# A change to a kernel

A Trainium2 kernel in Tile for eight cores. Each change is traced through the code before it is run; then its result is given, and at the end why.

## The inputs

From the reference program:

~~~python
D_MODEL = 1024
BATCH = 1
SEQ = 512
DEPTH = 1
HEAD_DIM = 64
MOBA_HEADS = 8
SB_HEADS = 8
MOBA_WIDTH = MOBA_HEADS * HEAD_DIM
SB_WIDTH = SB_HEADS * HEAD_DIM
MOBA_BLOCK = 256
MOBA_TOPK = 3
MOBA_QCHUNK = 64
SB_QBLOCK = 128
ROPE_THETA = 10000.0
D_FF = 2816
CONV_WIDTH = 3
N_BRANCHES = 2
RMS_EPS = 1e-6
NEG = -1e30
IN_SIZES = (MOBA_WIDTH, MOBA_WIDTH, MOBA_WIDTH, SB_WIDTH, SB_WIDTH, SB_WIDTH, N_BRANCHES * D_MODEL)
IN_COLS = sum(IN_SIZES)
IN_SPLITS = tuple(int(s) for s in np.cumsum(IN_SIZES)[:-1])
kernel_name = "hybrid_moba_stickbreaking_convglu"
_drawn_inputs = setup_float32
def setup_float32(seed: int = 0) -> dict:
    key = jax.random.key(0)
    ks = jax.random.split(key, 14)
    f32 = jnp.float32
    nrm = lambda k, shape, fan: jax.random.normal(k, shape, f32) * (fan ** -0.5)
    return {
        "x": jax.random.normal(ks[0], (BATCH, SEQ, D_MODEL), f32),
        "g_mix": 1.0 + 0.01 * jax.random.normal(ks[1], (DEPTH, D_MODEL), f32),
        "w_in": nrm(ks[2], (DEPTH, D_MODEL, IN_COLS), D_MODEL),
        "b_gate": 0.01 * jax.random.normal(ks[3], (DEPTH, N_BRANCHES * D_MODEL), f32),
        "w_branch_a": nrm(ks[4], (DEPTH, MOBA_WIDTH, D_MODEL), MOBA_WIDTH),
        "w_branch_b": nrm(ks[5], (DEPTH, SB_WIDTH, D_MODEL), SB_WIDTH),
        "w_out": nrm(ks[6], (DEPTH, D_MODEL, D_MODEL), D_MODEL),
        "g_ffn": 1.0 + 0.01 * jax.random.normal(ks[7], (DEPTH, D_MODEL), f32),
        "w_up": nrm(ks[8], (DEPTH, D_MODEL, 2 * D_FF), D_MODEL),
        "conv_w": nrm(ks[9], (DEPTH, CONV_WIDTH, 2 * D_FF), CONV_WIDTH),
        "conv_b": 0.01 * jax.random.normal(ks[10], (DEPTH, 2 * D_FF), f32),
        "w_down": nrm(ks[11], (DEPTH, D_FF, D_MODEL), D_FF),
        "g_final": 1.0 + 0.01 * jax.random.normal(ks[12], (D_MODEL,), f32),
    }
def setup_float32(seed=0):
    import zlib
    import numpy as np
    out = dict(_drawn_inputs(seed))
    spreads = {}
    factors = {'g_mix': 8.0, 'b_gate': 30.934, 'g_ffn': 32.687, 'conv_b': 32.635, 'g_final': 33.324}
    for name, (base, spread) in spreads.items():
        noise = np.random.default_rng([zlib.crc32(name.encode()), seed]).standard_normal(out[name].shape)
        drawn = base * np.exp(spread * noise) if base else spread * noise
        out[name] = __import__('jax').numpy.asarray(drawn.astype(out[name].dtype))
    for name, factor in factors.items():
        out[name] = (out[name] * factor).astype(out[name].dtype)
    return out
def setup_inputs():
    return {k: jnp.asarray(v).astype(jnp.bfloat16) for k, v in setup_float32(0).items()}
~~~

## The kernel

This version passes the check below.

~~~python
import numpy as np
import concourse.bass as bass
from concourse import mybir
BF = mybir.dt.bfloat16
F32 = mybir.dt.float32
F32R = mybir.dt.float32r
ACT = mybir.ActivationFunctionType
OP = mybir.AluOpType
AX = mybir.AxisListType
ENG = mybir.EngineType
NEG = -1e30
C8 = ("core_a", "core_b", "hbm")
CHT = [(0, 128), (128, 128), (256, 96)]
def input_shard_spec():
    return {
        "w_branch_a": (None, None, C8),
        "w_branch_b": (None, None, C8),
        "w_out": (None, None, C8),
        "w_down": (None, C8, None),
    }
def _tables():
    i = np.arange(128)
    ident = np.eye(128)
    mask_qk = np.where(i[None, :] > i[:, None], NEG, 0.0)
    mask_kq = np.where(i[None, :] < i[:, None], NEG, 0.0)
    mask_b = np.where(i[None, :] <= i[:, None], NEG, 0.0)
    tri = np.where(i[:, None] >= i[None, :], -8.0, 0.0)
    comb = (i[:, None] % 32 == i[None, :] % 32).astype(np.float64)
    sel = np.zeros((128, 2, 32))
    for t in range(2):
        sel[i, t, t * 16 + i % 16] = 1.0
    tab = np.concatenate([ident, mask_qk, mask_kq, mask_b, tri, comb, sel.reshape(128, 64)], 1)
    pos = np.arange(512, dtype=np.float32)
    inv = (np.float32(10000.0) ** (-np.arange(32, dtype=np.float32) / np.float32(32))).astype(np.float32)
    ang = pos[:, None] * inv[None, :]
    rope = np.concatenate([np.cos(ang), np.sin(ang)], 1).astype(np.float32)
    rope = rope.reshape(4, 128, 64).transpose(1, 0, 2).reshape(128, 256)
    return tab, np.ascontiguousarray(rope)
def kernel(tc, ins, outs):
    import ml_dtypes
    nc = tc.nc
    G = [list(range(8))]
    x_d = ins["x"][0]
    w_in = ins["w_in"][0]
    w_up = ins["w_up"][0]
    tab_np, rope_np = _tables()
    id_d = nc.inline_tensor(tab_np[:, 0:128].astype(ml_dtypes.bfloat16))
    tab_d = nc.inline_tensor(tab_np[:, 128:].astype(ml_dtypes.bfloat16))
    rope_d = nc.inline_tensor(rope_np)
    with tc.sbuf_pool(name="sb", bufs=1) as sb, tc.sbuf_pool(name="wk", bufs=2) as wk, tc.psum_pool(name="ps", bufs=8) as ps:
        def bank(shape=(128, 512), dt=F32, name="bk"):
            return ps.tile(list(shape), dt, tag="bank", name=name)
        x_sb = sb.tile([128, 4, 1024], BF, name="x_sb")
        identb_t = sb.tile([128, 128], BF, name="identb")
        identb = identb_t[:]
        stg1 = sb.tile([8, 128], BF, name="stg1")
        rope = sb.tile([128, 4, 2, 32], F32, name="rope")
        tab = sb.tile([128, 5, 128], BF, name="tab")
        selb = sb.tile([128, 2, 32], BF, name="selb")
        nc.scalar.dma_start(out=identb, in_=id_d[:, :])
        nc.scalar.dma_start(out=stg1[:], in_=ins["g_mix"][0].rearrange("(k p) -> k p", p=128))
        nc.sync.dma_start(out=x_sb[:, 0, :], in_=x_d[0:128, :])
        nc.sync.dma_start(out=x_sb[:, 1, :], in_=x_d[128:256, :])
        pid = nc.sync.partition_id()
        pid_v = nc.vector.partition_id()
        pid_p = nc.gpsimd.partition_id()
        wq = sb.tile([128, 8, 6, 64], BF, name="wq")
        w_qkv = w_in[:, 0:3072].rearrange("(k p) (s c) -> p k s c", p=128, c=512)
        def load_wq(k):
            nc.sync.dma_start(out=wq[:, k, :, :], in_=w_qkv[:, k, :, bass.ds(pid * 64, 64)])
        for k in range(2):
            load_wq(k)
        nc.sync.dma_start(out=x_sb[:, 2, :], in_=x_d[256:384, :])
        for k in range(2, 4):
            load_wq(k)
        nc.sync.dma_start(out=x_sb[:, 3, :], in_=x_d[384:512, :])
        for k in range(4, 8):
            load_wq(k)
        nc.scalar.dma_start(out=rope[:].rearrange("p a b c -> p (a b c)"), in_=rope_d[:, :])
        nc.scalar.dma_start(out=tab[:].rearrange("p a b -> p (a b)"), in_=tab_d[:, 0:640])
        nc.scalar.dma_start(out=selb[:].rearrange("p a b -> p (a b)"), in_=tab_d[:, 640:704])
        wg = sb.tile([128, 8, 2, 128], BF, name="wg")
        for i in range(2):
            nc.sync.dma_start(
                out=wg[:, :, i, :],
                in_=w_in[:, bass.ds(pid * 128 + 3072 + i * 1024, 128)].rearrange("(k p) c -> p k c", p=128),
            )
        stg = sb.tile([64, 128], BF, name="stg")
        nc.gpsimd.memset(stg[:], 0.0)
        cw2 = ins["conv_w"][0].rearrange("i (v c) -> i v c", v=2)
        cb2 = ins["conv_b"][0].rearrange("(v c) -> v c", v=2)
        nc.gpsimd.dma_start(out=stg[0:8, :], in_=ins["g_ffn"][0].rearrange("(k p) -> k p", p=128))
        nc.gpsimd.dma_start(out=stg[8:10, :], in_=ins["b_gate"][0].rearrange("(i d) -> i d", i=2)[:, bass.ds(pid_p * 128, 128)])
        for i in range(3):
            nc.gpsimd.dma_start(out=stg[10 + 4 * i:14 + 4 * i, :], in_=cw2[i][:, bass.ds(pid_p * 352, 256)].rearrange("v (j p) -> v j p", p=128))
        nc.gpsimd.dma_start(out=stg[22:28, 0:96], in_=cw2[:, :, bass.ds(pid_p * 352 + 256, 96)])
        nc.gpsimd.dma_start(out=stg[28:32, :], in_=cb2[:, bass.ds(pid_p * 352, 256)].rearrange("v (j p) -> v j p", p=128))
        nc.gpsimd.dma_start(out=stg[32:34, 0:96], in_=cb2[:, bass.ds(pid_p * 352 + 256, 96)])
        wab = sb.tile([128, 8, 128], BF, name="wab")
        nc.sync.dma_start(out=wab[0:64], in_=ins["w_branch_a"][0].rearrange("(r p) c -> p r c", p=64))
        nc.sync.dma_start(out=wab[64:128], in_=ins["w_branch_b"][0].rearrange("(r p) c -> p r c", p=64))
        wo = sb.tile([128, 8, 128], BF, name="wo")
        nc.sync.dma_start(out=wo[:], in_=ins["w_out"][0].rearrange("(k p) c -> p k c", p=128))
        wu = sb.tile([128, 8, 2, 352], BF, name="wu")
        wu_d = w_up.rearrange("(k p) (v c) -> p k v c", p=128, v=2)
        for k2 in range(0, 8, 2):
            for gv in range(2):
                nc.sync.dma_start(out=wu[:, k2:k2 + 2, gv, :], in_=wu_d[:, k2:k2 + 2, gv, bass.ds(pid * 352, 352)])
        wd = sb.tile([128, 3, 1024], BF, name="wd")
        nc.sync.dma_start(out=wd[:, 0:2, :], in_=ins["w_down"][0][0:256, :].rearrange("(j p) d -> p j d", p=128))
        nc.sync.dma_start(out=wd[0:96, 2, :], in_=ins["w_down"][0][256:352, :])
        gfin = sb.tile([128, 256], BF, name="gfin")
        for dq in range(4):
            nc.sync.dma_start(out=gfin[32 * dq:32 * dq + 32, :], in_=ins["g_final"][dq * 256:(dq + 1) * 256].unsqueeze(0).broadcast_to([32, 256]))
        onesb_t = sb.tile([128, 128], BF, name="onesb")
        onesb = onesb_t[:]
        nc.gpsimd.memset(onesb, 1.0)
        mhalf = sb.tile([128, 4], F32, name="mhalf")
        nc.gpsimd.memset(mhalf[:], -0.5)
        identf_t = sb.tile([128, 128], F32, name="identf")
        identf = identf_t[:]
        nc.gpsimd.tensor_copy(identf, identb)
        mqk, mkq, mb, comb_b = tab[:, 0, :], tab[:, 1, :], tab[:, 2, :], tab[:, 4, :]
        def rsqrt(out, in_, scale):
            p, n = out.shape
            nc.gpsimd.tensor_scalar(out, in_, scale, 1e-6, op0=OP.mult, op1=OP.add)
            nc.gpsimd.tensor_tensor(out, out, mhalf[0:p, 0:n], op=OP.pow)
        qAz = sb.tile([128, 512], F32R, name="qAz")
        qBz = sb.tile([128, 512], F32R, name="qBz")
        kTr = sb.tile([128, 512], F32R, name="kTr")
        zf = sb.tile([128, 512], F32, name="zf")
        nc.gpsimd.memset(zf[:], 0.0)
        nc.gpsimd.tensor_copy(qAz[64:128, :], zf[64:128, :])
        nc.gpsimd.tensor_copy(qBz[0:64, :], zf[0:64, :])
        vA = sb.tile([128, 4, 65], BF, name="vA")
        vB = sb.tile([128, 4, 128], BF, name="vB")
        nc.gpsimd.memset(vA[:, :, 64:65], 1.0)
        nc.gpsimd.memset(vB[:, :, 0:64], 0.0)
        pv1 = bank((128, 8), BF, name="pv1")
        nc.tensor.transpose(pv1[:], stg1[:], identb[0:8, 0:8])
        gmixt = sb.tile([128, 8], F32, name="gmixt")
        nc.vector.tensor_copy(gmixt[:], pv1[:])
        gmix = lambda k: gmixt[:, k:k + 1]
        ss = sb.tile([128, 4], F32, name="ss")
        rstd = sb.tile([128, 4], F32, name="rstd")
        xT = sb.tile([128, 8, 512], BF, name="xT")
        whi = sb.tile([128, 8, 384], BF, name="whi")
        wlo = sb.tile([128, 8, 128], BF, name="wlo")
        def x_tile(t):
            pt = bank((128, 8, 128), BF, name="pt")
            for k in range(8):
                nc.tensor.transpose(pt[:, k, :], x_sb[:, t, k * 128:(k + 1) * 128], identb)
            nc.vector.tensor_copy(xT[:, 0:4, t * 128:(t + 1) * 128], pt[:, 0:4, :])
            nc.scalar.copy(xT[:, 4:8, t * 128:(t + 1) * 128], pt[:, 4:8, :])
        def x_sq(t):
            junk = wk.tile([128, 1024], BF, name="junk", tag="gs")
            nc.scalar.activation(junk[:], x_sb[:, t, :], ACT.Square, scale=1.0 / 32.0, accum_out=ss[:, t:t + 1])
        def w_scale(k):
            w = wq[:, k].rearrange("p s c -> p (s c)")
            nc.vector.tensor_scalar_mul(whi[:, k, :], w, gmix(k))
            nc.vector.scalar_tensor_tensor(wlo[:, k, :], w[:, 0:128], gmix(k), whi[:, k, 0:128], op0=OP.mult, op1=OP.subtract)
        pp = {}
        def proj(ts_, k):
            for t in ts_:
                if k == 0:
                    pp[t] = bank(name=f"pp{t}")
                xt = xT[:, k, t * 128:(t + 1) * 128]
                nc.tensor.matmul(pp[t][:, 0:384], xt, whi[:, k, :], start=(k == 0), stop=False)
                nc.tensor.matmul(pp[t][:, 0:128], xt, wlo[:, k, :], start=False, stop=(k == 7))
        x_tile(0)
        x_sq(0)
        w_scale(0)
        x_tile(1)
        x_sq(1)
        for k in range(8):
            if k < 7:
                w_scale(k + 1)
            proj((0, 1), k)
            if k in (2, 4):
                x_tile(1 + k // 2)
                x_sq(1 + k // 2)
        rsqrt(rstd[:], ss[:], 1.0)
        ropes = sb.tile([128, 4, 2, 32], F32, name="ropes")
        for t in range(4):
            nc.vector.tensor_scalar_mul(ropes[:, t], rope[:, t], rstd[:, t:t + 1])
        trir_t = sb.tile([128, 3, 128], F32R, name="trir")
        trir, fullr, onesr = trir_t[:, 0, :], trir_t[:, 1, :], trir_t[:, 2, :]
        qk = sb.tile([128, 4, 2, 2, 64], F32, name="qk")
        def rope_tile(t):
            p_ = pp[t]
            pa = p_[:, 0:128].rearrange("p (a h d) -> p a h d", a=2, h=2)
            t1 = wk.tile([128, 2, 2, 32], F32, name="t1")
            t2 = wk.tile([128, 2, 2, 32], F32, name="t2")
            c_ = ropes[:, t, 0, :]
            s_ = ropes[:, t, 1, :].unsqueeze(1).broadcast_to([128, 2, 32])
            nc.vector.tensor_mul(t1[:].rearrange("p a h d -> p (a h) d"), p_[:, 0:128].rearrange("p (a d) -> p a d", a=4), c_.unsqueeze(1).broadcast_to([128, 4, 32]))
            nc.vector.scalar_tensor_tensor(t2[:, :, 0, :], pa[:, :, 1, :], -1.0, s_, op0=OP.mult, op1=OP.mult)
            nc.vector.tensor_mul(t2[:, :, 1, :], pa[:, :, 0, :], s_)
            nc.vector.tensor_add(qk[:, t, :, 0, :], t1[:].rearrange("p a h d -> p a (h d)"), t2[:].rearrange("p a h d -> p a (h d)"))
            nc.scalar.activation(qk[:, t, :, 1, :], p_[:, 192:320].rearrange("p (a d) -> p a d", a=2), ACT.Copy, scale=rstd[:, t:t + 1])
            nc.scalar.activation(vA[:, t, 0:64], p_[:, 128:192], ACT.Copy, scale=rstd[:, t:t + 1])
            nc.scalar.activation(vB[:, t, 64:128], p_[:, 320:384], ACT.Copy, scale=rstd[:, t:t + 1])
        def qk_transpose(h):
            pqk = bank((128, 2, 256), F32, name="pqk")
            for j in range(2):
                for a in range(2):
                    nc.tensor.transpose(pqk[:, a, j * 128:(j + 1) * 128], qk[:, 2 * h + j, a].rearrange("p b d -> p (b d)"), identf)
            hs = slice(h * 256, h * 256 + 256)
            nc.vector.tensor_copy(kTr[:, hs], pqk[:, 1, :])
            nc.scalar.copy(qBz[64:128, hs], pqk[64:128, 0, :])
            nc.vector.tensor_copy(qAz[0:64, hs], pqk[0:64, 0, :])
        rope_tile(0)
        rope_tile(1)
        for k in range(5):
            proj((2, 3), k)
        qk_transpose(0)
        for k in range(5, 8):
            proj((2, 3), k)
        nc.gpsimd.tensor_copy(trir, tab[:, 3, :])
        nc.gpsimd.tensor_scalar(fullr, onesb, -8.0, None, op0=OP.mult)
        nc.gpsimd.tensor_copy(onesr, onesb)
        yT = [sb.tile([128, 256], BF, name=f"yT{h}") for h in range(2)]
        yall = [sb.tile([128, 8, 256], BF, name=f"yall{h}") for h in range(2)]
        mg = [sb.tile([128, 256], BF, name=f"mg{h}") for h in range(2)]
        mall = [sb.tile([128, 8, 256], BF, name=f"mall{h}") for h in range(2)]
        x2 = [sb.tile([128, 256], BF, name=f"x2_{h}") for h in range(2)]
        x2all = [sb.tile([128, 8, 256], BF, name=f"x2all{h}") for h in range(2)]
        sp2 = [sb.tile([128, 2], F32, name=f"sp2_{h}") for h in range(2)]
        sp2all = [sb.tile([128, 8, 2], F32, name=f"sp2all{h}") for h in range(2)]
        part = [sb.tile([128, 1024], BF, name=f"part{t}") for t in range(4)]
        recv = [sb.tile([128, 1024], BF, name=f"recv{t}") for t in range(4)]
        fin = [sb.tile([128, 256], BF, name=f"fin{h}") for h in range(2)]
        finall = [sb.tile([128, 8, 256], BF, name=f"finall{h}") for h in range(2)]
        shared = [a[:] for l in (yall, mall, x2all, sp2all, recv, finall) for a in l]
        cctx = tc.collective(replica_groups=G, shared_outs=shared, sems=14)
        cc = cctx.__enter__()
        sems = list(cc.sems)
        def gather(dst, src):
            sem = sems.pop(0)
            inc = cc.remote_dma_broadcast_einops(dst, src, remote_sem=sem, repeat="R p f -> S p R f")
            cc.wait_inc(sem, inc, acquire=[dst])
        def a2a(dst, src):
            sem = sems.pop(0)
            inc = cc.remote_dma_broadcast_einops(dst, src, remote_sem=sem, rearrange="R (S p) f -> S (R p) f", sizes={"S": 8, "R": 8})
            cc.wait_inc(sem, inc, acquire=[dst])
        def zblocks(h):
            res = []
            for b0 in range(0, 2 * h + 2, 2):
                pz = bank(name="pz")
                c = 0
                blk = []
                for kt in (b0, b0 + 1):
                    q0 = max(kt * 128, h * 256)
                    w = (h + 1) * 256 - q0
                    blk.append((kt, c, q0, w))
                    c += w
                res.append((pz, blk, c))
            return res
        def scores(pz, kt, c, q0, w, q_, mask, stop):
            nc.tensor.matmul(pz[:, c:c + w], kTr[:, kt * 128:(kt + 1) * 128], q_[:, q0:q0 + w], start=(c == 0), stop=False, skip_group_check=True)
            if q0 == kt * 128:
                nc.tensor.matmul(pz[:, c:c + 128], identb, mask, start=False, stop=stop, skip_group_check=True)
        spl, zb = {}, {}
        def sb_scores(h):
            zb[h] = zblocks(h)
            for (pz, blk, n) in zb[h]:
                for (kt, c, q0, w) in blk:
                    scores(pz, kt, c, q0, w, qBz, mb, True)
                s_ = sb.tile([128, 512], F32R, name=f"sp{h}_{blk[0][0]}")
                nc.scalar.activation(s_[:, 0:n], pz[:, 0:n], ACT.Softplus, scale=0.125)
                for (kt, c, q0, w) in blk:
                    spl[h, kt] = (s_, c, q0, w)
        def moba_max(h):
            m = wk.tile([128, 2], F32, name="m")
            dg = wk.tile([128, 2, 128], BF, name="dg")
            for j in range(2):
                qt = 2 * h + j
                pS = bank(name="pS")
                n = (qt + 1) * 128
                nc.tensor.matmul(pS[:, 0:n], qAz[:, qt * 128:(qt + 1) * 128], kTr[:, 0:n], start=True, stop=False, skip_group_check=True)
                nc.tensor.matmul(pS[:, n - 128:n], identb, mqk, start=False, stop=True, skip_group_check=True)
                nc.vector.tensor_reduce(m[:, j:j + 1], pS[:, 0:n], axis=AX.X, op=OP.max, negate=True)
                nc.vector.tensor_scalar_mul(dg[:, j, :], identb, m[:, j:j + 1])
            return dg
        def moba_exp(h, dg):
            res = []
            for (pz, blk, n) in zblocks(h):
                for (kt, c, q0, w) in blk:
                    scores(pz, kt, c, q0, w, qAz, mkq, False)
                    o = (q0 - h * 256) // 128
                    nc.tensor.matmul(pz[:, c:c + w], onesb, dg[:, o:2, :].rearrange("p a b -> p (a b)"), start=False, stop=True, skip_group_check=True)
                pT = wk.tile([128, 512], BF, name="pT", bufs=3)
                nc.scalar.activation(pT[:, 0:n], pz[:, 0:n], ACT.Exp, scale=0.125)
                res.append((pT, blk))
            return res
        def moba_pv(h, pts):
            pyA = bank((128, 2, 65), name="pyA")
            rs = wk.tile([128, 2], F32, name="rs")
            yq = wk.tile([128, 2, 64], BF, name="yq")
            for j in range(2):
                qt = 2 * h + j
                for pT, blk in pts:
                    for (kt, c, q0, w) in blk:
                        o = c + qt * 128 - q0
                        if kt <= qt:
                            nc.tensor.matmul(pyA[:, j, :], pT[:, o:o + 128], vA[:, kt, :], start=(kt == 0), stop=(kt == qt))
            nc.vector.reciprocal(rs[:], pyA[:, :, 64])
            for j in range(2):
                nc.vector.tensor_scalar_mul(yq[:, j, :], pyA[:, j, 0:64], rs[:, j:j + 1])
            return yq
        def moba_out(h, yq):
            pyT = bank((64, 256), BF, name="pyT")
            for j in range(2):
                nc.tensor.transpose(pyT[:, j * 128:(j + 1) * 128], yq[:, j, :], identb)
            nc.vector.tensor_copy(yT[h][0:64, :], pyT[:])
        def sb_exp(h):
            res = []
            for (pz, blk, n) in zb[h]:
                for (kt, c, q0, w) in blk:
                    for kt2 in range(kt, 2 * h + 2):
                        s_, c2, q2, w2 = spl[h, kt2]
                        qs = max(q2, q0)
                        nc.tensor.matmul(pz[:, c + qs - q0:c + w], trir if kt2 == kt else fullr, s_[:, c2 + qs - q2:c2 + w2], start=False, stop=(kt2 == 2 * h + 1), skip_group_check=True)
                aT = wk.tile([128, 512], BF, name="aT", bufs=3)
                nc.scalar.activation(aT[:, 0:n], pz[:, 0:n], ACT.Exp, scale=0.125)
                res.append((aT, blk))
            return res
        def sb_pv(h, ats):
            pyB = bank(name="pyB")
            first = True
            for aT, blk in ats:
                for (kt, c, q0, w) in blk:
                    o = q0 - h * 256
                    nc.tensor.matmul(pyB[:, o:256], vB[:, kt, :], aT[:, c:c + w], start=first, stop=(kt == 2 * h + 1), skip_group_check=True)
                    first = False
            nc.scalar.copy(yT[h][64:128, :], pyB[64:128, 0:256])
        rbc = sb.tile([128, 512], F32, name="rbc")
        tg = sb.tile([128, 2, 512], F32, name="tg")
        bhalf = sb.tile([128, 2], F32, name="bhalf")
        vec = sb.tile([128, 64], F32, name="vec")
        diag = sb.tile([128, 4, 128], F32R, name="diag")
        def gate_prep():
            pv = bank((128, 64), BF, name="pv")
            nc.tensor.transpose(pv[:], stg[:], identb[0:64, 0:64])
            nc.vector.tensor_copy(vec[:], pv[:])
            nc.vector.tensor_scalar_mul(bhalf[:], vec[:, 8:10], 0.5)
            pbc = bank(name="pbc")
            for t in range(4):
                nc.vector.tensor_scalar_mul(diag[:, t, :], identf, rstd[:, t:t + 1])
                nc.tensor.matmul(pbc[:, t * 128:(t + 1) * 128], onesr, diag[:, t, :], start=True, stop=True)
            nc.scalar.copy(rbc[:], pbc[:])
        def gate_w(ks):
            for k in ks:
                nc.vector.tensor_scalar_mul(wg[:, k], wg[:, k], gmix(k))
        gs_l = {}
        def gate_mm(i):
            pg = bank(name="pg")
            for k in range(8):
                nc.tensor.matmul(pg[:], wg[:, k, i, :], xT[:, k, :], start=(k == 0), stop=(k == 7))
            gs_l[i] = wk.tile([128, 512], F32, name="gs", tag="gs")
            nc.vector.tensor_mul(gs_l[i][:], pg[:], rbc[:])
        def gate_tanh(i):
            nc.scalar.activation(tg[:, i, :], gs_l[i][:], ACT.Tanh, bias=bhalf[:, i:i + 1], scale=0.5)
        sb_scores(0)
        dg0 = moba_max(0)
        gate_prep()
        rope_tile(2)
        rope_tile(3)
        gate_w(range(8))
        pA0 = moba_exp(0, dg0)
        aB0 = sb_exp(0)
        qk_transpose(1)
        gate_mm(0)
        yq0 = moba_pv(0, pA0)
        sb_pv(0, aB0)
        sb_scores(1)
        moba_out(0, yq0)
        gather(yall[0][:], yT[0][:])
        dg1 = moba_max(1)
        gate_mm(1)
        pA1 = moba_exp(1, dg1)
        aB1 = sb_exp(1)
        gate_tanh(0)
        gate_tanh(1)
        yq1 = moba_pv(1, pA1)
        sb_pv(1, aB1)
        moba_out(1, yq1)
        gather(yall[1][:], yT[1][:])
        gffn = lambda k: vec[:, k:k + 1]
        def cvec(i, gv, j, n):
            if i < 3:
                c = 10 + 4 * i + 2 * gv + j if j < 2 else 22 + 2 * i + gv
            else:
                c = 28 + 2 * gv + j if j < 2 else 32 + gv
            return vec[0:n, c:c + 1]
        def branch(h):
            pA = bank(name="pA")
            pB = bank(name="pB")
            for r in range(8):
                nc.tensor.matmul(pA[:, 0:256], wab[0:64, r, :], yall[h][0:64, r, :], start=(r == 0), stop=(r == 7))
                nc.tensor.matmul(pB[:, 0:256], wab[64:128, r, :], yall[h][64:128, r, :], start=(r == 0), stop=(r == 7))
            m0 = wk.tile([128, 256], F32, name="m0")
            m1 = wk.tile([128, 256], F32, name="m1")
            hs = slice(h * 256, (h + 1) * 256)
            nc.vector.scalar_tensor_tensor(m0[:], tg[:, 0, hs], 1.0, pA[:, 0:256], op0=OP.add, op1=OP.mult)
            nc.vector.scalar_tensor_tensor(m1[:], tg[:, 1, hs], 1.0, pB[:, 0:256], op0=OP.add, op1=OP.mult)
            nc.vector.tensor_add(mg[h][:], m0[:], m1[:])
            gather(mall[h][:], mg[h][:])
        def outproj(h):
            po = bank(name="po")
            for r in range(8):
                nc.tensor.matmul(po[:, 0:256], wo[:, r, :], mall[h][:, r, :], start=(r == 0), stop=(r == 7))
            nc.vector.scalar_tensor_tensor(x2[h][:], po[:, 0:256], 0.5, xT[:, bass.ds(pid_v, 1), h * 256:(h + 1) * 256].rearrange("p a f -> p (a f)"), op0=OP.mult, op1=OP.add)
            gather(x2all[h][:], x2[h][:])
            sqx = wk.tile([128, 256], BF, name="sqx")
            nc.vector.tensor_mul(sqx[:], x2[h][:], x2[h][:])
            psq = bank((128, 2), F32, name="psq")
            for j in range(2):
                nc.tensor.matmul(psq[:, j:j + 1], sqx[:, j * 128:(j + 1) * 128], onesb[:, 0:1], start=True, stop=True)
            nc.vector.tensor_copy(sp2[h][:], psq[:])
            gather(sp2all[h][:], sp2[h][:])
        for k in range(4):
            nc.vector.tensor_scalar_mul(wu[:, k], wu[:, k], gffn(k))
        branch(0)
        for k in range(4, 8):
            nc.vector.tensor_scalar_mul(wu[:, k], wu[:, k], gffn(k))
        branch(1)
        outproj(0)
        outproj(1)
        u_sb = [sb.tile([128, 2, 514], BF, name=f"u{j}") for j in range(3)]
        for j in range(3):
            nc.gpsimd.memset(u_sb[j][:, :, 0:2], 0.0)
        act = sb.tile([128, 3, 512], BF, name="act")
        xs = sb.tile([128, 8, 4, 16], BF, name="xs")
        h2s = {}
        def norm2(h):
            r2 = wk.tile([128, 2], F32, name="r2")
            nc.vector.tensor_reduce(r2[:], sp2all[h][:].rearrange("p r t -> p t r"), axis=AX.X, op=OP.add)
            rsqrt(r2[:], r2[:], 1.0 / 1024.0)
            d2 = wk.tile([128, 2, 128], BF, name="d2")
            pb2 = bank(name="pb2")
            for j in range(2):
                nc.vector.tensor_scalar_mul(d2[:, j, :], identb, r2[:, j:j + 1])
                nc.tensor.matmul(pb2[:, j * 128:(j + 1) * 128], onesb, d2[:, j, :], start=True, stop=True)
            b2 = wk.tile([128, 256], BF, name="b2")
            nc.vector.tensor_copy(b2[:], pb2[:, 0:256])
            h2 = wk.tile([128, 8, 256], BF, name="h2")
            for k in range(0, 8, 2):
                nc.vector.tensor_mul(h2[:, k:k + 2, :], x2all[h][:, k:k + 2, :], b2[:].unsqueeze(1).broadcast_to([128, 2, 256]))
            h2s[h] = h2
            nc.gpsimd.tensor_copy(
                xs[:, :, 2 * h:2 * h + 2, :],
                x2all[h][:].rearrange("p k (t s c) -> p k t s c", t=2, s=8)[:, :, :, bass.ds(pid_p, 1), :].rearrange("p k t s c -> p k t (s c)"),
            )
        def up(h, j):
            c0, n = CHT[j]
            o = h * 256
            vv = []
            for gv in range(2):
                pu = bank(name="pu")
                for k in range(8):
                    nc.tensor.matmul(pu[0:n, 0:256], wu[:, k, gv, c0:c0 + n], h2s[h][:, k, :], start=(k == 0), stop=(k == 7))
                u = u_sb[j][0:n, gv, :]
                nc.scalar.copy(u[:, 2 + o:258 + o], pu[0:n, 0:256])
                v0 = wk.tile([128, 256], F32, name=f"v0_{gv}")
                v1 = wk.tile([128, 256], F32, name=f"v1_{gv}")
                v2 = wk.tile([128, 256], F32, name=f"v2_{gv}")
                nc.scalar.activation(v0[0:n], pu[0:n, 0:256], ACT.Identity, scale=cvec(2, gv, j, n), bias=cvec(3, gv, j, n))
                nc.vector.scalar_tensor_tensor(v1[0:n], u[:, 1 + o:257 + o], cvec(1, gv, j, n), v0[0:n], op0=OP.mult, op1=OP.add)
                nc.vector.scalar_tensor_tensor(v2[0:n], u[:, o:256 + o], cvec(0, gv, j, n), v1[0:n], op0=OP.mult, op1=OP.add)
                vv.append(v2)
            sg = wk.tile([128, 256], F32, name="sg")
            nc.scalar.activation(sg[0:n], vv[0][0:n], ACT.Silu)
            nc.vector.tensor_mul(act[0:n, j, o:o + 256], sg[0:n], vv[1][0:n])
        def down(h):
            pd = {}
            for j, (c0, n) in enumerate(CHT):
                for t in (2 * h, 2 * h + 1):
                    for dh in range(2):
                        if j == 0:
                            pd[t, dh] = bank(name="pd")
                        nc.tensor.matmul(pd[t, dh][:], act[0:n, j, t * 128:(t + 1) * 128], wd[0:n, j, dh * 512:(dh + 1) * 512], start=(j == 0), stop=(j == 2))
            for t in (2 * h, 2 * h + 1):
                nc.vector.tensor_copy(part[t][:, 0:512], pd[t, 0][:])
                nc.scalar.copy(part[t][:, 512:1024], pd[t, 1][:])
                a2a(recv[t][:], part[t][:])
        combf = sb.tile([128, 128], F32, name="combf")
        nc.gpsimd.tensor_copy(combf[:], comb_b)
        def final(h):
            pf = bank((128, 256), name="pf")
            for k in range(8):
                dq = k // 2
                nc.tensor.matmul(pf[32 * dq:32 * dq + 32, (k % 2) * 128:(k % 2) * 128 + 128], xs[:, k, 2 * h:2 * h + 2, :].rearrange("p t c -> p (t c)"), identb, start=(k % 2 == 0), stop=False, skip_group_check=True, tile_position=(0, 32 * dq))
            for t in range(2):
                for dq in range(4):
                    nc.tensor.matmul(pf[32 * dq:32 * dq + 32, :], selb[:, t, :], recv[2 * h + t][:, dq * 256:(dq + 1) * 256], start=False, stop=(t == 1), skip_group_check=True, tile_position=(0, 32 * dq))
            fs = wk.tile([128, 1], F32, name="fs")
            junk2 = wk.tile([128, 256], BF, name="junk2")
            nc.scalar.activation(junk2[:], pf[:], ACT.Square, scale=1.0 / 32.0, accum_out=fs[:])
            pc = bank((128, 1), name="pc")
            nc.tensor.matmul(pc[:], combf[:], fs[:], start=True, stop=True)
            fr = wk.tile([128, 1], F32, name="fr")
            nc.vector.tensor_scalar(fr[:], pc[:], 1e-6, None, op0=OP.add)
            nc.gpsimd.tensor_tensor(fr[:], fr[:], mhalf[:, 0:1], op=OP.pow)
            nc.vector.scalar_tensor_tensor(fin[h][:], pf[:], fr[:, 0:1], gfin[:], op0=OP.mult, op1=OP.mult)
            gather(finall[h][:], fin[h][:])
        norm2(0)
        up(0, 0)
        up(0, 1)
        up(0, 2)
        norm2(1)
        up(1, 0)
        down(0)
        up(1, 1)
        up(1, 2)
        final(0)
        down(1)
        final(1)
        cctx.__exit__(None, None, None)
        ov = outs[0][0].rearrange("(h t r p) (q d) -> h q t p r d", h=2, t=2, r=8, q=4)
        for h in range(2):
            for dq in range(4):
                for t in range(2):
                    p0 = 32 * dq + 16 * t
                    eng = nc.sync if t == 0 else nc.scalar
                    eng.dma_start(out=ov[h, dq, t], in_=finall[h][p0:p0 + 16, :, :])
~~~

## The check

Each version is built for the chip and then run in the instruction-level simulator with its race detector on. The run must end, and the outputs must be finite and agree with the reference within bounds. A version can fail by a data race, a semaphore race, a deadlock, NaN or inf, wrong values, a read of memory that it has not written, or a refusal by the build. The simulator fills memory that was never written with NaN and refuses most reads of bytes that still belong to an earlier tile. Tile gives a tile its slot at its first write; tiles of one tag take their slots in the order in which the code first writes them, while other ready work may be reordered; a deadlock over slots is found when the kernel is built.

## Change 1, to the kernel above

~~~diff
--- before.py
+++ after.py
@@ -57,9 +57,9 @@
         rope = sb.tile([128, 4, 2, 32], F32, name="rope")
         tab = sb.tile([128, 5, 128], BF, name="tab")
         selb = sb.tile([128, 2, 32], BF, name="selb")
+        nc.sync.dma_start(out=x_sb[:, 0, :], in_=x_d[0:128, :])
         nc.scalar.dma_start(out=identb, in_=id_d[:, :])
         nc.scalar.dma_start(out=stg1[:], in_=ins["g_mix"][0].rearrange("(k p) -> k p", p=128))
-        nc.sync.dma_start(out=x_sb[:, 0, :], in_=x_d[0:128, :])
         nc.sync.dma_start(out=x_sb[:, 1, :], in_=x_d[128:256, :])
         pid = nc.sync.partition_id()
         pid_v = nc.vector.partition_id()
@@ -68,17 +68,14 @@
         w_qkv = w_in[:, 0:3072].rearrange("(k p) (s c) -> p k s c", p=128, c=512)
         def load_wq(k):
             nc.sync.dma_start(out=wq[:, k, :, :], in_=w_qkv[:, k, :, bass.ds(pid * 64, 64)])
-        for k in range(2):
+        for k in range(6):
             load_wq(k)
         nc.sync.dma_start(out=x_sb[:, 2, :], in_=x_d[256:384, :])
-        for k in range(2, 4):
+        for k in range(6, 8):
             load_wq(k)
         nc.sync.dma_start(out=x_sb[:, 3, :], in_=x_d[384:512, :])
-        for k in range(4, 8):
-            load_wq(k)
-        nc.scalar.dma_start(out=rope[:].rearrange("p a b c -> p (a b c)"), in_=rope_d[:, :])
-        nc.scalar.dma_start(out=tab[:].rearrange("p a b -> p (a b)"), in_=tab_d[:, 0:640])
-        nc.scalar.dma_start(out=selb[:].rearrange("p a b -> p (a b)"), in_=tab_d[:, 640:704])
+        nc.sync.dma_start(out=rope[:].rearrange("p a b c -> p (a b c)"), in_=rope_d[:, :])
+        nc.sync.dma_start(out=tab[:].rearrange("p a b -> p (a b)"), in_=tab_d[:, 0:640])
         wg = sb.tile([128, 8, 2, 128], BF, name="wg")
         for i in range(2):
             nc.sync.dma_start(
@@ -86,20 +83,26 @@
                 in_=w_in[:, bass.ds(pid * 128 + 3072 + i * 1024, 128)].rearrange("(k p) c -> p k c", p=128),
             )
         stg = sb.tile([64, 128], BF, name="stg")
-        nc.gpsimd.memset(stg[:], 0.0)
         cw2 = ins["conv_w"][0].rearrange("i (v c) -> i v c", v=2)
         cb2 = ins["conv_b"][0].rearrange("(v c) -> v c", v=2)
-        nc.gpsimd.dma_start(out=stg[0:8, :], in_=ins["g_ffn"][0].rearrange("(k p) -> k p", p=128))
-        nc.gpsimd.dma_start(out=stg[8:10, :], in_=ins["b_gate"][0].rearrange("(i d) -> i d", i=2)[:, bass.ds(pid_p * 128, 128)])
-        for i in range(3):
-            nc.gpsimd.dma_start(out=stg[10 + 4 * i:14 + 4 * i, :], in_=cw2[i][:, bass.ds(pid_p * 352, 256)].rearrange("v (j p) -> v j p", p=128))
-        nc.gpsimd.dma_start(out=stg[22:28, 0:96], in_=cw2[:, :, bass.ds(pid_p * 352 + 256, 96)])
-        nc.gpsimd.dma_start(out=stg[28:32, :], in_=cb2[:, bass.ds(pid_p * 352, 256)].rearrange("v (j p) -> v j p", p=128))
-        nc.gpsimd.dma_start(out=stg[32:34, 0:96], in_=cb2[:, bass.ds(pid_p * 352 + 256, 96)])
+        def load_stg():
+            nc.sync.dma_start(out=stg[0:8, :], in_=ins["g_ffn"][0].rearrange("(k p) -> k p", p=128))
+            nc.sync.dma_start(out=stg[8:10, :], in_=ins["b_gate"][0].rearrange("(i d) -> i d", i=2)[:, bass.ds(pid * 128, 128)])
+            for i in range(3):
+                nc.sync.dma_start(out=stg[10 + 4 * i:14 + 4 * i, :], in_=cw2[i][:, bass.ds(pid * 352, 256)].rearrange("v (j p) -> v j p", p=128))
+            nc.sync.dma_start(out=stg[22:28, 0:96], in_=cw2[:, :, bass.ds(pid * 352 + 256, 96)])
+            nc.sync.dma_start(out=stg[28:32, :], in_=cb2[:, bass.ds(pid * 352, 256)].rearrange("v (j p) -> v j p", p=128))
+            nc.sync.dma_start(out=stg[32:34, 0:96], in_=cb2[:, bass.ds(pid * 352 + 256, 96)])
+        onesb_t = sb.tile([128, 128], BF, name="onesb")
+        onesb = onesb_t[:]
+        nc.gpsimd.memset(onesb, 1.0)
+        nc.gpsimd.memset(stg[:], 0.0)
+        load_stg()
         wab = sb.tile([128, 8, 128], BF, name="wab")
         nc.sync.dma_start(out=wab[0:64], in_=ins["w_branch_a"][0].rearrange("(r p) c -> p r c", p=64))
         nc.sync.dma_start(out=wab[64:128], in_=ins["w_branch_b"][0].rearrange("(r p) c -> p r c", p=64))
         wo = sb.tile([128, 8, 128], BF, name="wo")
+        nc.sync.dma_start(out=selb[:].rearrange("p a b -> p (a b)"), in_=tab_d[:, 640:704])
         nc.sync.dma_start(out=wo[:], in_=ins["w_out"][0].rearrange("(k p) c -> p k c", p=128))
         wu = sb.tile([128, 8, 2, 352], BF, name="wu")
         wu_d = w_up.rearrange("(k p) (v c) -> p k v c", p=128, v=2)
@@ -112,9 +115,6 @@
         gfin = sb.tile([128, 256], BF, name="gfin")
         for dq in range(4):
             nc.sync.dma_start(out=gfin[32 * dq:32 * dq + 32, :], in_=ins["g_final"][dq * 256:(dq + 1) * 256].unsqueeze(0).broadcast_to([32, 256]))
-        onesb_t = sb.tile([128, 128], BF, name="onesb")
-        onesb = onesb_t[:]
-        nc.gpsimd.memset(onesb, 1.0)
         mhalf = sb.tile([128, 4], F32, name="mhalf")
         nc.gpsimd.memset(mhalf[:], -0.5)
         identf_t = sb.tile([128, 128], F32, name="identf")
@@ -136,6 +136,11 @@
         vB = sb.tile([128, 4, 128], BF, name="vB")
         nc.gpsimd.memset(vA[:, :, 64:65], 1.0)
         nc.gpsimd.memset(vB[:, :, 0:64], 0.0)
+        man = tc.manual_schedule(engines={ENG.PE})
+        man.__enter__()
+        warm = bank(name="warm")
+        for i in range(16):
+            nc.tensor.matmul(warm[:, 0:128], onesb, onesb, start=True, stop=True)
         pv1 = bank((128, 8), BF, name="pv1")
         nc.tensor.transpose(pv1[:], stg1[:], identb[0:8, 0:8])
         gmixt = sb.tile([128, 8], F32, name="gmixt")
@@ -151,7 +156,10 @@
             for k in range(8):
                 nc.tensor.transpose(pt[:, k, :], x_sb[:, t, k * 128:(k + 1) * 128], identb)
             nc.vector.tensor_copy(xT[:, 0:4, t * 128:(t + 1) * 128], pt[:, 0:4, :])
-            nc.scalar.copy(xT[:, 4:8, t * 128:(t + 1) * 128], pt[:, 4:8, :])
+            if t < 2:
+                nc.vector.tensor_copy(xT[:, 4:8, t * 128:(t + 1) * 128], pt[:, 4:8, :])
+            else:
+                nc.scalar.copy(xT[:, 4:8, t * 128:(t + 1) * 128], pt[:, 4:8, :])
         def x_sq(t):
             junk = wk.tile([128, 1024], BF, name="junk", tag="gs")
             nc.scalar.activation(junk[:], x_sb[:, t, :], ACT.Square, scale=1.0 / 32.0, accum_out=ss[:, t:t + 1])
@@ -167,22 +175,29 @@
                 xt = xT[:, k, t * 128:(t + 1) * 128]
                 nc.tensor.matmul(pp[t][:, 0:384], xt, whi[:, k, :], start=(k == 0), stop=False)
                 nc.tensor.matmul(pp[t][:, 0:128], xt, wlo[:, k, :], start=False, stop=(k == 7))
+        ropes = sb.tile([128, 4, 2, 32], F32, name="ropes")
+        def rstd_tiles(a, b):
+            rsqrt(rstd[:, a:b], ss[:, a:b], 1.0)
+            for t in range(a, b):
+                nc.vector.tensor_scalar_mul(ropes[:, t], rope[:, t], rstd[:, t:t + 1])
         x_tile(0)
         x_sq(0)
         w_scale(0)
         x_tile(1)
         x_sq(1)
+        w_scale(1)
         for k in range(8):
-            if k < 7:
-                w_scale(k + 1)
+            if k < 6:
+                w_scale(k + 2)
             proj((0, 1), k)
-            if k in (2, 4):
-                x_tile(1 + k // 2)
-                x_sq(1 + k // 2)
-        rsqrt(rstd[:], ss[:], 1.0)
-        ropes = sb.tile([128, 4, 2, 32], F32, name="ropes")
-        for t in range(4):
-            nc.vector.tensor_scalar_mul(ropes[:, t], rope[:, t], rstd[:, t:t + 1])
+            if k == 3:
+                x_tile(2)
+            if k == 5:
+                x_tile(3)
+                rstd_tiles(0, 2)
+        x_sq(2)
+        x_sq(3)
+        rstd_tiles(2, 4)
         trir_t = sb.tile([128, 3, 128], F32R, name="trir")
         trir, fullr, onesr = trir_t[:, 0, :], trir_t[:, 1, :], trir_t[:, 2, :]
         qk = sb.tile([128, 4, 2, 2, 64], F32, name="qk")
@@ -213,12 +228,12 @@
         rope_tile(1)
         for k in range(5):
             proj((2, 3), k)
+        nc.gpsimd.tensor_copy(trir, tab[:, 3, :])
+        nc.gpsimd.tensor_scalar(fullr, onesb, -8.0, None, op0=OP.mult)
+        nc.gpsimd.tensor_copy(onesr, onesb)
         qk_transpose(0)
         for k in range(5, 8):
             proj((2, 3), k)
-        nc.gpsimd.tensor_copy(trir, tab[:, 3, :])
-        nc.gpsimd.tensor_scalar(fullr, onesb, -8.0, None, op0=OP.mult)
-        nc.gpsimd.tensor_copy(onesr, onesb)
         yT = [sb.tile([128, 256], BF, name=f"yT{h}") for h in range(2)]
         yall = [sb.tile([128, 8, 256], BF, name=f"yall{h}") for h in range(2)]
         mg = [sb.tile([128, 256], BF, name=f"mg{h}") for h in range(2)]
@@ -346,46 +361,54 @@
             nc.vector.tensor_scalar_mul(bhalf[:], vec[:, 8:10], 0.5)
             pbc = bank(name="pbc")
             for t in range(4):
-                nc.vector.tensor_scalar_mul(diag[:, t, :], identf, rstd[:, t:t + 1])
+                nc.gpsimd.tensor_scalar_mul(diag[:, t, :], identf, rstd[:, t:t + 1])
                 nc.tensor.matmul(pbc[:, t * 128:(t + 1) * 128], onesr, diag[:, t, :], start=True, stop=True)
             nc.scalar.copy(rbc[:], pbc[:])
         def gate_w(ks):
             for k in ks:
                 nc.vector.tensor_scalar_mul(wg[:, k], wg[:, k], gmix(k))
         gs_l = {}
-        def gate_mm(i):
-            pg = bank(name="pg")
-            for k in range(8):
+        pgs = {}
+        def gate_mm(i, ks):
+            if ks[0] == 0:
+                pgs[i] = bank(name="pg")
+            pg = pgs[i]
+            for k in ks:
                 nc.tensor.matmul(pg[:], wg[:, k, i, :], xT[:, k, :], start=(k == 0), stop=(k == 7))
+            if ks[-1] < 7:
+                return
             gs_l[i] = wk.tile([128, 512], F32, name="gs", tag="gs")
             nc.vector.tensor_mul(gs_l[i][:], pg[:], rbc[:])
         def gate_tanh(i):
             nc.scalar.activation(tg[:, i, :], gs_l[i][:], ACT.Tanh, bias=bhalf[:, i:i + 1], scale=0.5)
+        lo, hi = range(4), range(4, 8)
+        gate_w(range(8))
         sb_scores(0)
         dg0 = moba_max(0)
-        gate_prep()
         rope_tile(2)
         rope_tile(3)
-        gate_w(range(8))
+        gate_mm(0, lo)
         pA0 = moba_exp(0, dg0)
         aB0 = sb_exp(0)
-        qk_transpose(1)
-        gate_mm(0)
+        gate_mm(0, hi)
+        gate_prep()
         yq0 = moba_pv(0, pA0)
         sb_pv(0, aB0)
-        sb_scores(1)
+        qk_transpose(1)
         moba_out(0, yq0)
         gather(yall[0][:], yT[0][:])
+        gate_mm(1, lo)
+        sb_scores(1)
         dg1 = moba_max(1)
-        gate_mm(1)
+        gate_mm(1, hi)
         pA1 = moba_exp(1, dg1)
         aB1 = sb_exp(1)
-        gate_tanh(0)
-        gate_tanh(1)
         yq1 = moba_pv(1, pA1)
         sb_pv(1, aB1)
         moba_out(1, yq1)
         gather(yall[1][:], yT[1][:])
+        gate_tanh(0)
+        gate_tanh(1)
         gffn = lambda k: vec[:, k:k + 1]
         def cvec(i, gv, j, n):
             if i < 3:
@@ -437,53 +460,59 @@
             r2 = wk.tile([128, 2], F32, name="r2")
             nc.vector.tensor_reduce(r2[:], sp2all[h][:].rearrange("p r t -> p t r"), axis=AX.X, op=OP.add)
             rsqrt(r2[:], r2[:], 1.0 / 1024.0)
-            d2 = wk.tile([128, 2, 128], BF, name="d2")
+            d2 = wk.tile([128, 2, 128], F32R, name="d2")
             pb2 = bank(name="pb2")
             for j in range(2):
-                nc.vector.tensor_scalar_mul(d2[:, j, :], identb, r2[:, j:j + 1])
-                nc.tensor.matmul(pb2[:, j * 128:(j + 1) * 128], onesb, d2[:, j, :], start=True, stop=True)
-            b2 = wk.tile([128, 256], BF, name="b2")
+                nc.vector.tensor_scalar_mul(d2[:, j, :], identf, r2[:, j:j + 1])
+                nc.tensor.matmul(pb2[:, j * 128:(j + 1) * 128], onesr, d2[:, j, :], start=True, stop=True)
+            b2 = wk.tile([128, 256], F32, name="b2")
             nc.vector.tensor_copy(b2[:], pb2[:, 0:256])
-            h2 = wk.tile([128, 8, 256], BF, name="h2")
-            for k in range(0, 8, 2):
-                nc.vector.tensor_mul(h2[:, k:k + 2, :], x2all[h][:, k:k + 2, :], b2[:].unsqueeze(1).broadcast_to([128, 2, 256]))
-            h2s[h] = h2
+            h2s[h] = b2
             nc.gpsimd.tensor_copy(
                 xs[:, :, 2 * h:2 * h + 2, :],
                 x2all[h][:].rearrange("p k (t s c) -> p k t s c", t=2, s=8)[:, :, :, bass.ds(pid_p, 1), :].rearrange("p k t s c -> p k t (s c)"),
             )
-        def up(h, j):
+        pus = {}
+        def up_mm(h, j):
+            c0, n = CHT[j]
+            for gv in range(2):
+                pu = bank(name="pu")
+                for k in range(8):
+                    nc.tensor.matmul(pu[0:n, 0:256], wu[:, k, gv, c0:c0 + n], x2all[h][:, k, :], start=(k == 0), stop=(k == 7))
+                pus[h, j, gv] = pu
+        def up_act(h, j):
             c0, n = CHT[j]
             o = h * 256
             vv = []
             for gv in range(2):
-                pu = bank(name="pu")
-                for k in range(8):
-                    nc.tensor.matmul(pu[0:n, 0:256], wu[:, k, gv, c0:c0 + n], h2s[h][:, k, :], start=(k == 0), stop=(k == 7))
                 u = u_sb[j][0:n, gv, :]
-                nc.scalar.copy(u[:, 2 + o:258 + o], pu[0:n, 0:256])
+                nc.vector.tensor_mul(u[:, 2 + o:258 + o], pus[h, j, gv][0:n, 0:256], h2s[h][0:n, :])
                 v0 = wk.tile([128, 256], F32, name=f"v0_{gv}")
                 v1 = wk.tile([128, 256], F32, name=f"v1_{gv}")
                 v2 = wk.tile([128, 256], F32, name=f"v2_{gv}")
-                nc.scalar.activation(v0[0:n], pu[0:n, 0:256], ACT.Identity, scale=cvec(2, gv, j, n), bias=cvec(3, gv, j, n))
+                nc.scalar.activation(v0[0:n], u[:, 2 + o:258 + o], ACT.Identity, scale=cvec(2, gv, j, n), bias=cvec(3, gv, j, n))
                 nc.vector.scalar_tensor_tensor(v1[0:n], u[:, 1 + o:257 + o], cvec(1, gv, j, n), v0[0:n], op0=OP.mult, op1=OP.add)
                 nc.vector.scalar_tensor_tensor(v2[0:n], u[:, o:256 + o], cvec(0, gv, j, n), v1[0:n], op0=OP.mult, op1=OP.add)
                 vv.append(v2)
             sg = wk.tile([128, 256], F32, name="sg")
             nc.scalar.activation(sg[0:n], vv[0][0:n], ACT.Silu)
             nc.vector.tensor_mul(act[0:n, j, o:o + 256], sg[0:n], vv[1][0:n])
-        def down(h):
-            pd = {}
-            for j, (c0, n) in enumerate(CHT):
-                for t in (2 * h, 2 * h + 1):
+        def up(h, j):
+            up_mm(h, j)
+            up_act(h, j)
+        pd = {}
+        def down(h, js):
+            for t in (2 * h, 2 * h + 1):
+                for j in js:
+                    c0, n = CHT[j]
                     for dh in range(2):
                         if j == 0:
                             pd[t, dh] = bank(name="pd")
                         nc.tensor.matmul(pd[t, dh][:], act[0:n, j, t * 128:(t + 1) * 128], wd[0:n, j, dh * 512:(dh + 1) * 512], start=(j == 0), stop=(j == 2))
-            for t in (2 * h, 2 * h + 1):
-                nc.vector.tensor_copy(part[t][:, 0:512], pd[t, 0][:])
-                nc.scalar.copy(part[t][:, 512:1024], pd[t, 1][:])
-                a2a(recv[t][:], part[t][:])
+                if js[-1] == 2:
+                    nc.vector.tensor_copy(part[t][:, 0:512], pd[t, 0][:])
+                    nc.scalar.copy(part[t][:, 512:1024], pd[t, 1][:])
+                    a2a(recv[t][:], part[t][:])
         combf = sb.tile([128, 128], F32, name="combf")
         nc.gpsimd.tensor_copy(combf[:], comb_b)
         def final(h):
@@ -510,12 +539,14 @@
         up(0, 2)
         norm2(1)
         up(1, 0)
-        down(0)
         up(1, 1)
+        down(0, (0, 1, 2))
         up(1, 2)
+        down(1, (0, 1))
         final(0)
-        down(1)
+        down(1, (2,))
         final(1)
+        man.__exit__(None, None, None)
         cctx.__exit__(None, None, None)
         ov = outs[0][0].rearrange("(h t r p) (q d) -> h q t p r d", h=2, t=2, r=8, q=4)
         for h in range(2):
~~~

### Trace

1. The diff, hunk by hunk.
 - Loads: `identb`/`stg1` now follow x tile 0. `load_wq` becomes 0-5, 6-7, and rope, tab and selb move to the sync queue.
 - `stg` loads move from gpsimd to sync with `pid` for `pid_p`; `onesb` is made earlier.
 - `man = tc.manual_schedule(engines={ENG.PE})` opens. 16 warm matmuls write a new bank `warm`.
 - `x_tile` sends its second copy to VectorE for t < 2. `w_scale` runs two ahead; `rstd_tiles` splits the rsqrt.
 - The `trir`/`fullr`/`onesr` writes move before `qk_transpose(0)`. `diag` is made on gpsimd.
 - `gate_mm` is split into `lo` and `hi`; `gate_w`, `gate_mm`, `gate_prep`, `qk_transpose(1)`, `sb_scores(1)` and `gate_tanh` are reordered.
 - `norm2` keeps a float32 `b2` instead of `h2`; `up` is split and applies `b2` after the matmul.
 - `down` takes a list of chunks; the tail order changes; `man` closes before `cctx`.

2. Loads. Every `load_wq(k)` for k = 0..7 is still issued once (0-5, then 6-7), and x tiles 0..3 each load once. `selb` is loaded beside `wo`, and its reader is `final`. `nc.gpsimd.memset(stg[:], 0.0)` stands before `load_stg()` in code, so the overlap of bytes is a tracked write-after-write. `pid` and `pid_p` are both partition ids of the same core, and `pid_p` still serves `xs`. No rows of `stg` change: 0:8, 8:10, 10:22, 22:28, 28:32, 32:34.

3. Warm matmuls. `onesb` is written by `nc.gpsimd.memset(onesb, 1.0)` earlier in the code, so the bf16 operands are defined. Each has `start=True` and writes 128 float32 columns, 512 bytes, of one bank. Nothing reads `warm`, and its slot can go after the last matmul.

4. Does PE program order exhaust the eight banks early? Tiles in order are warm, pv1, pt0, pt1, pp0, pp1, pt2, pt3: eight. The next, pp2 and pp3, can take the slots of warm and pv1, whose users are finished without later PE work. pqk follows when a pt has been evacuated by its copies, which depend only on earlier transposes. No cycle appears here.

5. Projection and statistics. At k = 0, `w_scale(2)` runs after `w_scale(0)` and `w_scale(1)`; at k = 5, `w_scale(7)` runs; at k = 6 and 7 nothing is left to do. So `whi[:, k]` always precedes `proj((0, 1), k)`. Tiles 2 and 3 of `xT` are written at k = 3 and k = 5, before `proj((2, 3), k)`. `rstd_tiles(0, 2)` reads `ss[:, 0:2]`, written by `x_sq(0)` and `x_sq(1)`. `rstd_tiles(2, 4)` comes after `x_sq(2)` and `x_sq(3)`. The slice `mhalf[0:p, 0:n]` has n = 2, which fits. All four ropes columns are written before `rope_tile(0)`.

6. The moved constants. `trir` and `fullr` are first read in `sb_exp(0)` and `onesr` in `gate_prep`; all three are written earlier now. The gpsimd `diag` product takes SBUF operands only, so the rule that GpSimd cannot touch PSUM is not met.

7. The gate order needs each read matched with its writer. The main sequence now is `gate_w(range(8))`, `sb_scores(0)`, `moba_max(0)`, `rope_tile(2)`, `rope_tile(3)`, `gate_mm(0, lo)`, `moba_exp`, `sb_exp`, `gate_mm(0, hi)`, `gate_prep()`. First call: `ks` is 0..3, so `pgs[0]` is made, four matmuls run, and `if ks[-1] < 7: return` leaves, since 3 < 7. Second call: `ks` is 4..7, `ks[0]` is 4, so the old bank is reused. Matmuls 4..7 run with stop at 7, and 7 < 7 is false, so control goes on to
 `nc.vector.tensor_mul(gs_l[i][:], pg[:], rbc[:])`.
Who has written `rbc` by then?

8. `rbc` is made by `rbc = sb.tile([128, 512], F32, name="rbc")`, which writes nothing. A search for its writer gives one line, `nc.scalar.copy(rbc[:], pbc[:])`, the last line of `gate_prep`. In the passing code `gate_prep()` stood right after `dg0 = moba_max(0)`, well ahead of `gate_mm(0)`. After the change the call stands one line after `gate_mm(0, hi)`. The multiply therefore reads all 512 columns of `rbc` before any write exists.

9. Could the scheduler move the copy ahead? Dependencies are tracked in the order of the trace: the later copy to `rbc` is a write after a read, so it is held behind the multiply. Freedom to reorder ready work does not turn a later write into the source of an earlier read. The tile also receives its slot at its first write, so at the multiply it has neither data nor a settled place. The read meets unwritten memory, whether it is refused when traced or when simulated. If it got through, the bytes would be NaN and flow into `gs`, `tg` and `mg`.

10. The other reads of `gate_prep` products. `gate_mm(1, hi)` comes after `gate_prep()`, so its `rbc` is written. `gate_tanh` reads `bhalf` after it is written. The tag `gs` has two buffers, and `gs_l[0]` and `gs_l[1]` both live until the late tanh calls, with no third request in between. This part is sound.

11. Attention half 1. With `pgs[1]` open, two `pz` of `sb_scores(1)`, two `pS` and two moba `pz` make seven of eight banks. The PE reaches `sb_exp(1)` without needing the eighth.

12. `norm2` and `up`. `d2` and `onesr` are both F32R, so the matmul operands agree. `b2` has 256 float32 columns, each token's factor, equal across partitions, so multiplying `pu[0:n, 0:256]` by `h2s[h][0:n, :]` matches scaling the right operand first. That multiply has one PSUM and one SBUF input. The convolution reads columns `1 + o` and `o` of `u`, which hold normalized values, and columns 0:2 are zeroed.

13. `down` and the tail. `down(1, (0, 1))` opens four banks with start at j = 0; `final(0)` adds pf and pc, six in all; `down(1, (2,))` stops each group. Each pd is alone in its bank. `act[0:n, 2, ...]` for half 1 comes from `up(1, 2)`, earlier. SBUF falls, since two `h2` slots of 4096 bytes go and `d2` and `b2` grow by 512 bytes a slot.

14. Weighing. The bank counts, flags and other moved reads come out clean. One fault is certain on every schedule: the first gate's multiply takes `rbc` before `gate_prep()` has filled it. The forecast is a refused read of never-written memory, met ahead of any NaN at the output; a builder check naming it is the less likely form.

Verdict before the run: it reads memory that it has not written, or goes out of bounds (chance of passing: 3 in 100).

### Result

The version read memory that it had not written, or went out of bounds.

~~~text
concourse.bass_interp.WorkerFailure: Worker process crashed during simulation: 1 (exit code 1), 2 (exit code 1), 3 (exit code 1), 4 (exit code 1), 5 (exit code 1), 6 (exit code 1), 7 (exit code 1), 8 (exit code 1)
Worker 1 raised RuntimeError: Attempt to read data for sbuf tensor rbc_423 (id: 74) accessed memory that's uninitialized
(The other workers' errors are in this exception's `raised`, and on stderr.)
~~~

## Trying a fix

Steps 7 and 8 found it: the message's `rbc_423` is the tile `rbc`, read unwritten on all eight workers when `gate_mm(0, hi)` multiplies before `gate_prep()`. A repair can put that call ahead of the completing half; exchanging the two adjacent lines keeps the split.

~~~diff
--- before.py
+++ after.py
@@ -391,6 +391,6 @@
         pA0 = moba_exp(0, dg0)
         aB0 = sb_exp(0)
+        gate_prep()
         gate_mm(0, hi)
-        gate_prep()
         yq0 = moba_pv(0, pA0)
         sb_pv(0, aB0)
~~~

The copy into `rbc` now precedes both gate multiplies, so each has a writer. While `gate_prep` runs, `pgs[0]` stays open beside the half-0 score banks, `pv` and `pbc`: five of eight, and `pbc` needs nothing later on PE, so no cycle appears. The remaining risk is a fault in the later rewrites of `norm2`, `up` and `down`, which the stopped run may have hidden; recounting finds none. Chance of passing: 88 in 100.

The patched version passed the check.

The run confirms that `gate_prep()` ahead of `gate_mm(0, hi)` cures the fault and that the whole patched version passes, though it was not run on a chip. The message shows that eight workers crashed and gives the `rbc` error for worker 1; that all eight met this read follows from the code, which is the same for each core, and not from the message. Nothing of the split is given up. By the code's order `gate_prep()` could also stand before `gate_mm(0, lo)` (not run).

## Why change 1 failed

A read takes its data from a write that stands earlier in the code; a write traced later is ordered behind the read and cannot feed it. The check's statement on unwritten memory makes such a read a failure. Before the change, `gate_prep()` stood ahead of the unsplit `gate_mm(0)`; after it, the call came one line below `gate_mm(0, hi)`, whose multiply reads `rbc`. On a chip, by the code's order, the first gate would be multiplied by whatever bytes lay there instead of the row scales (not run).

The trace in hindsight. Step 7 decided it by following the second call, `gate_mm(0, hi)`, past the early return; step 8 found the single writer. Step 9 left open whether tracing or simulation would refuse the read; the message shows that the simulator did. The pass of the patched version, which differs only in the place of `gate_prep()`, settles for this check the doubts about bank slots, `down` and the tail. Steps 4 and 9 lean on how the scheduler treats tracked dependencies, which the kernel's lines do not show.

To carry over. When a helper is split or calls are reordered, find, for each buffer the helper reads, the lines that write it, and check that the writes to the bytes read still precede the part of the helper that does the read.
